# A change to a kernel

A Trainium2 kernel in Tile. Each change is traced through the code before it is run; then its result is given, and at the end why.

## The inputs

From the reference program:

~~~python
D_MODEL = 1024
BATCH = 1
SEQ = 1024
DEPTH = 1
D_MIX = D_MODEL
EPS = 1e-6
NEG = -1e30
FORCE = 1e6
F_FLOOR = 1e-30
NSA_HEADS = 8
NSA_KV_GROUPS = 2
NSA_HD = 64
CMP_LEN = 32
CMP_STRIDE = 16
CMP_HID = 256
SEL_BLOCK = 64
SEL_TOPK = 16
SEL_QBLOCK = 32
WINDOW = 512
WIN_QBLOCK = 128
HG_HEADS = 4
HG_DK = 128
HG_DV = 128
HG_CHUNK = 64
D_FF = 2752
NSA_WIDTH = NSA_HEADS * NSA_HD
HG_WIDTH = HG_HEADS * HG_DV
KV_W = NSA_KV_GROUPS * NSA_HD
IN_SIZES = (NSA_WIDTH, KV_W, KV_W, KV_W, KV_W, KV_W, KV_W, NSA_HEADS * 3,
            HG_HEADS * HG_DK, HG_HEADS * HG_DK, HG_WIDTH, HG_WIDTH)
IN_COLS = sum(IN_SIZES)
IN_SPLITS = tuple(int(v) for v in np.cumsum(IN_SIZES)[:-1])
kernel_name = "hymba_nsa_hgrn2_macaron_alibi"
_drawn_inputs = setup_inputs
def setup_inputs(seed: int = 0) -> dict:
    key = jax.random.key(seed)
    ks = jax.random.split(key, 20)
    nrm = lambda k, shape, s: jax.random.normal(k, shape, jnp.float32) * s
    gain = lambda k, shape: 1.0 + 0.02 * jax.random.normal(k, shape, jnp.float32)
    L = DEPTH
    return {
        "x": jax.random.normal(ks[0], (BATCH, SEQ, D_MODEL), jnp.float32),
        "ffn1_norm": gain(ks[1], (L, D_MODEL)),
        "ffn1_w_gu": nrm(ks[2], (L, D_MODEL, 2 * D_FF), D_MODEL ** -0.5),
        "ffn1_w_down": nrm(ks[3], (L, D_FF, D_MODEL), D_FF ** -0.5),
        "mix_norm": gain(ks[4], (L, D_MODEL)),
        "w_in": nrm(ks[5], (L, D_MODEL, IN_COLS), D_MODEL ** -0.5),
        "cmp_pos_k": nrm(ks[6], (L, CMP_LEN, NSA_HD), 0.02),
        "cmp_pos_v": nrm(ks[7], (L, CMP_LEN, NSA_HD), 0.02),
        "cmp_k_w1": nrm(ks[8], (L, CMP_LEN * NSA_HD, CMP_HID), (CMP_LEN * NSA_HD) ** -0.5),
        "cmp_k_w2": nrm(ks[9], (L, CMP_HID, NSA_HD), CMP_HID ** -0.5),
        "cmp_v_w1": nrm(ks[10], (L, CMP_LEN * NSA_HD, CMP_HID), (CMP_LEN * NSA_HD) ** -0.5),
        "cmp_v_w2": nrm(ks[11], (L, CMP_HID, NSA_HD), CMP_HID ** -0.5),
        "hgrn_lower_bound": nrm(ks[12], (L, HG_HEADS * HG_DK), 0.1),
        "hgrn_out_norm": gain(ks[13], (L, HG_DV)),
        "w_out": nrm(ks[14], (L, D_MIX, D_MODEL), D_MIX ** -0.5),
        "ffn2_norm": gain(ks[15], (L, D_MODEL)),
        "ffn2_w_gu": nrm(ks[16], (L, D_MODEL, 2 * D_FF), D_MODEL ** -0.5),
        "ffn2_w_down": nrm(ks[17], (L, D_FF, D_MODEL), D_FF ** -0.5),
        "final_norm": gain(ks[18], (D_MODEL,)),
    }
def setup_inputs(seed=0):
    import zlib
    import numpy as np
    out = dict(_drawn_inputs(seed))
    spreads = {}
    factors = {'ffn1_norm': 5.719,
     'mix_norm': 4.62,
     'cmp_pos_k': 200.0,
     'cmp_pos_v': 200.0,
     'hgrn_out_norm': 19.886,
     'ffn2_norm': 21.707,
     'final_norm': 24.589}
    for name, (base, spread) in spreads.items():
        noise = np.random.default_rng([zlib.crc32(name.encode()), seed]).standard_normal(out[name].shape)
        drawn = base * np.exp(spread * noise) if base else spread * noise
        out[name] = __import__('jax').numpy.asarray(drawn.astype(out[name].dtype))
    for name, factor in factors.items():
        out[name] = (out[name] * factor).astype(out[name].dtype)
    return out
~~~

## The kernel

This version passes the check below. Parts that the changes do not touch are left out, as marked.

~~~python
import math
from contextlib import ExitStack
import numpy as np
import concourse.bass as bass
import concourse.tile as tile
from concourse import mybir
F32 = mybir.dt.float32
F32R = mybir.dt.float32r
I32 = mybir.dt.int32
U8 = mybir.dt.uint8
BF = mybir.dt.bfloat16
AF = mybir.ActivationFunctionType
OP = mybir.AluOpType
PSUM = bass.MemoryType.PSUM
DRAM = bass.MemoryType.DRAM
S, D, FF = 1024, 1024, 2752
NT = S // 128
KT = D // 128
EPS = 1e-6
MAGIC = float(0x5F3759DF)
def gu_cols(j):
    n = min(128, FF - j * 128)
    return [(j * 128, j * 128 + n), (FF + j * 128, FF + j * 128 + n)]
GU = {j: gu_cols(j) for j in range(22)}
WIN = {"c": [(512, 768)], "v": [(896, 1024), (1152, 1304)], "k": [(768, 896), (1024, 1152)]}
# ... lines 26 to 28 left out
TILED = {"ffn1_w_gu": GU, "w_in": WIN, "ffn2_w_gu": GU}
def offsets(spec):
    at, o = {}, 0
    for k, cols in spec.items():
        n = sum(b - a for a, b in cols)
        at[k] = o, n
        o += n * D
    return at
def tiled(w, spec):
    out = []
    for cols in spec.values():
        t = np.concatenate([w[:, a:b] for a, b in cols], axis=1)
        out.append(t.reshape(KT, 128, -1).transpose(1, 0, 2).reshape(-1))
    return np.concatenate(out)
def layout(inputs):
    a = {k: np.asarray(v) for k, v in inputs.items()}
    for k, spec in TILED.items():
        a[k] = tiled(a[k][0], spec)
    a["xt"] = a["x"][0].T.copy()
    a["gt"] = np.concatenate([a[k][0].reshape(KT, 128).T for k in ("ffn1_norm", "mix_norm", "ffn2_norm")], axis=1)
    for k in ("ffn1_norm", "mix_norm", "ffn2_norm"):
        del a[k]
    return {k: np.ascontiguousarray(v) for k, v in a.items()}
class Net:
    def __init__(self, tc, ins, out):
        self.tc, self.nc, self.i, self.out = tc, tc.nc, ins, out
        self.n = 0
        self.off = {k: offsets(spec) for k, spec in TILED.items()}
    def wsrc(self, name, key):
        o, n = self.off[name][key]
        return self.i[name][o:o + n * D].rearrange("(p k c) -> p k c", p=128, k=KT)
    def nm(self, s):
        self.n += 1
        return f"{s}_{self.n}"
    def consts(self, ctx):
        tc, nc = self.tc, self.nc
        c = self.cp = ctx.enter_context(tc.tile_pool(name="const", bufs=1))
        it = c.tile([128, 128], F32, name="iota")
        nc.gpsimd.iota(it[:], pattern=[[1, 128]], base=0, channel_multiplier=-1,
                       allow_small_or_imprecise_dtypes=True)
        self.jp = it
        self.ident = c.tile([128, 128], F32, name="ident")
        nc.vector.tensor_scalar(self.ident[:], it[:], 0.0, None, op0=OP.is_equal)
    def load_gain(self, ap):
        self.gb = self.cp.tile([128, D], F32, name=self.nm("gb"), tag="gb")
        self.nc.sync.dma_start(out=self.gb[:], in_=ap.to_broadcast([128, D]))
    def load_gains_t(self):
        self.gt = self.cp.tile([128, 3 * KT], F32, name="gt")
        self.nc.scalar.dma_start(out=self.gt[:], in_=self.i["gt"])
    def banks(self, ctx, **tags):
        self.ps = ctx.enter_context(self.tc.tile_pool(name=self.nm("ps"), bufs=1, space=PSUM, reuse_waits="tile"))
        self.tags = tags
    def bank(self, tag="a"):
        return self.ps.tile([128, 512], F32, name=self.nm("b"), tag=tag, bufs=self.tags[tag])
    def split(self, hi, lo, src, hi_eng="pool", lo_eng="dve"):
        nc = self.nc
        if hi_eng == "pool":
            nc.gpsimd.tensor_scalar(out=hi, in0=src, scalar1=1.0, scalar2=1.0, op0=OP.mult, op1=OP.mult)
        else:
            nc.scalar.activation(out=hi, in_=src, func=AF.Copy)
        eng = nc.gpsimd if lo_eng == "pool" else nc.vector
        eng.tensor_tensor(out=lo, in0=src, in1=hi.bitcast(F32), op=OP.subtract)
    def mm3(self, ps, wh, wl, xh, xl, first, last):
        mm = self.nc.tensor.matmul
        mm(ps, wh, xh, start=first, stop=False)
        mm(ps, wh, xl, start=False, stop=False)
        mm(ps, wl, xh, start=False, stop=last)
    def rsqrt(self, pool, ss, n, count, tag):
        nc = self.nc
        t = pool.tile([128, 4 * n], F32, name=self.nm(tag), tag=tag, bufs=4)
        v, u, y, a = (t[:, i * n:(i + 1) * n] for i in range(4))
        nc.vector.tensor_scalar(out=v, in0=ss, scalar1=1.0 / count, scalar2=EPS, op0=OP.mult, op1=OP.add)
        nc.vector.tensor_scalar(out=y.bitcast(I32), in0=v.bitcast(I32), scalar1=-0.5, scalar2=MAGIC,
                                op0=OP.mult, op1=OP.add)
        nc.vector.tensor_scalar(out=u, in0=v, scalar1=-0.5, scalar2=None, op0=OP.mult)
        for _ in range(3):
            if n == 1:
                nc.vector.scalar_tensor_tensor(out=a, in0=y, scalar=y, in1=u, op0=OP.mult, op1=OP.mult)
            else:
                nc.vector.tensor_tensor(out=a, in0=y, in1=y, op=OP.mult)
                nc.vector.tensor_tensor(out=a, in0=a, in1=u, op=OP.mult)
            nc.vector.scalar_tensor_tensor(out=y, in0=a, scalar=1.5, in1=y, op0=OP.add, op1=OP.mult)
        return y
    def normT(self, pool, xh, xl, h, half, tag, gi, each=False):
        nc = self.nc
        ss = pool.tile([128, 4], F32, name=self.nm("ss4"), tag="ss4", bufs=2)
        xs, r = [], []
        for i in range(4):
            junk = pool.tile([128, D], BF, name=self.nm("jk"), tag="jk", bufs=1)
            nc.scalar.activation(out=junk[:], in_=h[half * 4 + i][:], func=AF.Square, accum_out=ss[:, i:i + 1])
            if each:
                r.append(self.rsqrt(pool, ss[:, i:i + 1], 1, D, "rs"))
        if not each:
            y = self.rsqrt(pool, ss[:], 4, D, "rs4")
            r = [y[:, i:i + 1] for i in range(4)]
        for i in range(4):
            xn = pool.tile([128, D], F32, name=self.nm("xn"), tag="xn", bufs=4)
            nc.vector.tensor_scalar(xn[:], h[half * 4 + i][:], r[i], None, op0=OP.mult)
            xs.append(xn)
        for kt in range(KT):
            b = self.bank(tag)
            for i in range(4):
                nc.tensor.transpose(b[:, i * 128:(i + 1) * 128], xs[i][:, kt * 128:(kt + 1) * 128], self.ident[:])
            g = self.gt[:, gi * KT + kt:gi * KT + kt + 1]
            hi = xh[kt // 2][half][:, kt % 2, :]
            nc.scalar.activation(out=hi, in_=b[:], func=AF.Copy, scale=g)
            nc.vector.scalar_tensor_tensor(out=xl[kt // 2][half][:, kt % 2, :], in0=b[:], scalar=g,
                                           in1=hi.bitcast(F32), op0=OP.mult, op1=OP.subtract)
    def normR(self, pool, h, half, ones, R, hr):
        nc = self.nc
        ss = pool.tile([128, 4], F32, name=self.nm("ss4"), tag="ss4", bufs=2)
        for i in range(4):
            junk = pool.tile([128, D], BF, name=self.nm("jk"), tag="jk", bufs=1)
            nc.scalar.activation(out=junk[:], in_=h[half * 4 + i][:], func=AF.Square, accum_out=ss[:, i:i + 1])
        y = self.rsqrt(pool, ss[:], 4, D, "rs4")
        b = self.bank("b")
        for i in range(4):
            dg = pool.tile([128, 128], F32, name=self.nm("dg"), tag="dg", bufs=2)
            nc.vector.tensor_scalar(dg[:], self.ident[:], y[:, i:i + 1], None, op0=OP.mult)
            nc.tensor.matmul(b[:, i * 128:(i + 1) * 128], ones, dg[:], start=True, stop=True)
        nc.scalar.activation(out=R[:, half * 512:half * 512 + 512], in_=b[:], func=AF.Copy)
        nc.vector.tensor_scalar(hr[:, half * 4:half * 4 + 4], y, 0.5, None, op0=OP.mult)
    def splitT(self, raw, X, kt, half, gi):
        nc = self.nc
        kp, e = kt // 2, kt % 2
        nc.sync.dma_start(out=raw[:, e, :], in_=self.i["xt"][kt * 128:kt * 128 + 128, half * 512:half * 512 + 512])
        g = self.gt[:, gi * KT + kt:gi * KT + kt + 1]
        hi = X[0][kp][half][:, e, :]
        nc.scalar.activation(out=hi, in_=raw[:, e, :], func=AF.Copy, scale=g)
        nc.vector.scalar_tensor_tensor(out=X[1][kp][half][:, e, :], in0=raw[:, e, :], scalar=g,
                                       in1=hi.bitcast(F32), op0=OP.mult, op1=OP.subtract)
    def warm(self, p):
        nc = self.nc
        z = p.tile([128, D], BF, name="z", tag="jk", bufs=1)
        nc.vector.memset(z[:, :520], 0.0)
        nc.scalar.activation(out=z[:, 514:515], in_=z[:, 512:513], func=AF.Copy)
        b = self.bank("b")
        for _ in range(9):
            nc.tensor.matmul(b[:], z[:, 128:256], z[:, :512], start=True, stop=True)
    def xt_tiles(self, pool, halves=(0, 1), kps=range(4)):
        t = [[[None, None] for _ in range(4)] for _ in range(2)]
        for half in halves:
            for kp in kps:
                for hl in range(2):
                    t[hl][kp][half] = pool.tile([128, 2, 512], F32R, name=self.nm("xT"), tag="xT", bufs=16)
        return t
    def wtile(self, pool, name, key, todo=None):
        nc, W = self.nc, self.WW
        src = self.wsrc(name, key)
        n = src.shape[2]
        h = pool.tile([128, KT, W], F32R, name=self.nm("wh"), tag="wh", bufs=2)
        l = pool.tile([128, KT, W], F32R, name=self.nm("wl"), tag="wl", bufs=2)
        raw = [pool.tile([128, 4, W], F32, name=self.nm("wr"), tag="wr", bufs=2) for _ in range(2)]
        def part(k0, m, *how):
            k = slice(k0, k0 + m)
            r = raw[k0 // 4][:, k0 % 4:k0 % 4 + m, :n]
            nc.sync.dma_start(out=r, in_=src[:, k])
            self.split(h[:, k, :n], l[:, k, :n], r, *how)
        if todo is None:
            for kh in range(2):
                part(kh * 4, 4)
        else:
            todo += [part]
        return [[t[:, kt, :n] for kt in range(KT)] for t in (h, l)]
    def wpages(self, c):
        h, l = [], []
        for kp in range(4):
            raw = self.ap.tile([128, 2, 256], F32, name=self.nm("wr"), tag="kr", bufs=4)
            self.nc.sync.dma_start(out=raw[:], in_=c[kp * 256:(kp + 1) * 256, :].rearrange("(k p) c -> p k c", p=128))
            th, tl = (self.qp.tile([128, 2, 256], F32R, name=self.nm("wq"), tag="qa", bufs=16) for _ in range(2))
            self.split(th[:], tl[:], raw[:])
            h += [th[:, 0, :], th[:, 1, :]]
            l += [tl[:, 0, :], tl[:, 1, :]]
        return h, l
    def gemm_fm(self, ps, w, c0, n, x, half):
        for kt in range(KT):
            self.mm3(ps, w[0][kt][:, c0:c0 + n], w[1][kt][:, c0:c0 + n],
                     x[0][kt // 2][half][:, kt % 2, :], x[1][kt // 2][half][:, kt % 2, :],
                     kt == 0, kt == KT - 1)
    def gemm_fm2(self, ps0, ps1, w, x, half):
        for kt in range(KT):
            for i, ps in enumerate((ps0, ps1)):
                c = slice(i * 128, i * 128 + 128)
                self.mm3(ps, w[0][kt][:, c], w[1][kt][:, c],
                         x[0][kt // 2][half][:, kt % 2, :], x[1][kt // 2][half][:, kt % 2, :],
                         kt == 0, kt == KT - 1)
    def ffn(self, pool, wp, h, x, name, first, order=range(NT), norm=None, njt=22, chunk=2):
        nc = self.nc
        w_down = self.i[name + "_w_down"][0]
        halves = (order[0] // 4, 1 - order[0] // 4)
        for j0 in range(0, njt, chunk):
            js = list(range(j0, min(j0 + chunk, njt)))
            HT = {}
            DW = {}
            w = dict(first) if j0 == 0 else {}
            for half, j in [(half, j) for half in halves for j in js] if j0 == 0 else \
                    [(half, j) for j in js for half in halves]:
                n = min(128, FF - j * 128)
                if j not in w:
                    w[j] = self.wtile(wp, name + "_w_gu", j)
                if 1:
                    g = self.bank()
                    if n == 128:
                        u = self.bank()
                        if norm and j == 0:
                            self.gemm_fm2(g[:], u[:], w[j], x, half)
                        else:
                            self.gemm_fm(g[:], w[j], 0, 128, x, half)
                            self.gemm_fm(u[:], w[j], 128, 128, x, half)
                        u = u[:]
                    else:
                        self.gemm_fm(g[:], w[j], 0, 128, x, half)
                        u = g[64:128, :]
                    sg = pool.tile([128, 512], F32, name=self.nm("sg"), tag="sg", bufs=2)
                    gs = g[:n]
                    if norm:
                        gs = sg[:n]
                        nc.vector.tensor_tensor(out=gs, in0=g[:n], in1=norm[0][:n, half * 512:half * 512 + 512], op=OP.mult)
                    nc.scalar.activation(out=sg[:n], in_=gs, func=AF.Silu)
                    nc.vector.tensor_tensor(out=sg[:n], in0=u, in1=sg[:n], op=OP.mult)
                    hh = pool.tile([128, 512], F32R, name=self.nm("hh"), tag="ht", bufs=8)
                    hl = n == 128 and pool.tile([128, 512], F32R, name=self.nm("hl"), tag="ht", bufs=8)
                    if n == 128:
                        self.split(hh[:], hl[:], sg[:], "act")
                    else:
                        nc.scalar.activation(out=hh[:64], in_=sg[:64], func=AF.Copy)
                        nc.vector.tensor_tensor(out=hh[64:], in0=sg[:64], in1=hh[:64].bitcast(F32), op=OP.subtract)
                    HT[j, half] = hh, hl
            for ch in range(2):
                for j in js:
                    n = min(128, FF - j * 128)
                    raw = pool.tile([128, 512], F32, name=self.nm("dr"), tag="dr", bufs=3)
                    for e in range(0, 128, n):
                        nc.sync.dma_start(out=raw[e:e + n], in_=w_down[j * 128:j * 128 + n, ch * 512:(ch + 1) * 512])
                    dh = pool.tile([128, 512], F32R, name=self.nm("dh"), tag="dw", bufs=8)
                    dl = pool.tile([128, 512], F32R, name=self.nm("dl"), tag="dw", bufs=8)
                    self.split(dh[:], dl[:], raw[:])
                    DW[j, ch] = dh, dl
            for tt in order:
                for ch in range(2):
                    b = self.bank("b")
                    c0 = (tt % 4) * 128
                    for j in js:
                        n = min(128, FF - j * 128)
                        hh, hl = HT[j, tt // 4]
                        dh, dl = DW[j, ch]
                        mm = nc.tensor.matmul
                        if hl:
                            mm(b[:], hl[:, c0:c0 + 128], dh[:], start=(j == js[0]), stop=False)
                        mm(b[:], hh[:, c0:c0 + 128], dh[:], start=not hl and j == js[0], stop=False)
                        mm(b[:], hh[:n, c0:c0 + 128], dl[:n], start=False, stop=(j == js[-1]))
                    hv = h[tt][:, ch * 512:(ch + 1) * 512]
                    nc.vector.scalar_tensor_tensor(out=hv, in0=b[:], scalar=norm[1][:, tt:tt + 1] if norm else 0.5, in1=hv, op0=OP.mult, op1=OP.add)
    def gemm_tm(self, ps, w, n, x, tt):
        half, c0 = tt // 4, (tt % 4) * 128
        for kt in range(KT):
            xh = x[0][kt // 2][half][:, kt % 2, c0:c0 + 128]
            xl = x[1][kt // 2][half][:, kt % 2, c0:c0 + 128]
            wh, wl = w[0][kt][:, :n], w[1][kt][:, :n]
            mm = self.nc.tensor.matmul
            mm(ps, xh, wh, start=kt == 0, stop=False)
            mm(ps, xh, wl, start=False, stop=False)
            mm(ps, xl, wh, start=False, stop=kt == KT - 1)
    def mixer_consts(self, tp):
        nc, c = self.nc, self.cp
        tmp = tp.tile([128, 4, 128], F32, name="ctmp", tag="sg", bufs=2)
        ti, tj, xf, up = (tmp[:, i, :] for i in range(4))
        ti, tj = ti.bitcast(I32), tj.bitcast(I32)
        nc.gpsimd.iota(ti, pattern=[[0, 128]], base=0, channel_multiplier=1)
        nc.gpsimd.iota(tj, pattern=[[1, 128]], base=0, channel_multiplier=0)
        nc.vector.tensor_tensor(out=ti, in0=ti, in1=tj, op=OP.bitwise_xor)
        nc.vector.tensor_copy(out=xf, in_=ti)
        nc.vector.tensor_scalar(up, self.jp[:], 0.0, None, op0=OP.is_gt)
        nc.vector.tensor_tensor(out=xf, in0=xf, in1=up, op=OP.mult)
        self.lev = []
        for l in range(5):
            m = 1 << l
            nc.vector.tensor_scalar(up, xf, float(m), None, op0=OP.is_ge)
            k = c.tile([128, 128], U8, name=f"lev{l}")
            nc.vector.scalar_tensor_tensor(out=k[:], in0=xf, scalar=float(2 * m), in1=up,
                                           op0=OP.is_lt, op1=OP.mult)
            self.lev.append(k)
        lb = c.tile([128, 4], F32, name="lb")
        nc.sync.dma_start(out=lb[:], in_=self.i["hgrn_lower_bound"].rearrange("o (h d) -> d (o h)", d=128))
        e = c.tile([128, 4], F32, name="lbe")
        r = c.tile([128, 4], F32, name="lbr")
        nc.vector.tensor_tensor(out=e[:], in0=lb[:], in1=lb[:], op=OP.subtract)
        nc.scalar.activation(out=e[:], in_=e[:], func=AF.Exp)
        nc.vector.reciprocal(out=r[:], in_=e[:])
        nc.vector.tensor_tensor(out=e[:], in0=e[:], in1=r[:], op=OP.mult)
        self.lb = c.tile([128, 4], F32, name="lbv")
        self.lb1 = c.tile([128, 4], F32, name="lb1")
        nc.vector.tensor_tensor(out=self.lb[:], in0=e[:], in1=e[:], op=OP.subtract)
        nc.vector.tensor_scalar(self.lb1[:], self.lb[:], -1.0, 1.0, op0=OP.mult, op1=OP.add)
        self.onorm = c.tile([128, 1], F32, name="onorm")
        nc.sync.dma_start(out=self.onorm[:], in_=self.i["hgrn_out_norm"].rearrange("o d -> d o"))
    def hgrn_proj(self, p, wp, x, hh):
        nc = self.nc
        w = self.wtile(wp, "w_in", ("qf", hh))
        u = [{}, {}]
        for half in range(2):
            t = u[half]
            b = self.bank()
            self.gemm_fm(b[:], w, 0, 128, x, half)
            q = t["q"] = p.tile([128, 512], F32, name=self.nm("q"), tag="qfk", bufs=12)
            nc.scalar.activation(out=q[:], in_=b[:], func=AF.Sigmoid)
            nc.vector.tensor_tensor(out=q[:], in0=b[:], in1=q[:], op=OP.mult)
            b = self.bank()
            self.gemm_fm(b[:], w, 128, 128, x, half)
            f = t["f"] = p.tile([128, 512], F32, name=self.nm("f"), tag="qfk", bufs=12)
            k = t["k"] = p.tile([128, 512], F32, name=self.nm("k"), tag="qfk", bufs=12)
            nc.scalar.activation(out=f[:], in_=b[:], func=AF.Sigmoid)
            nc.scalar.activation(out=k[:], in_=b[:], func=AF.Sigmoid, scale=-1.0)
            nc.vector.tensor_scalar(f[:], f[:], self.lb1[:, hh:hh + 1], self.lb[:, hh:hh + 1], op0=OP.mult, op1=OP.add)
            nc.vector.tensor_scalar(f[:], f[:], 1e-30, None, op0=OP.max)
            nc.vector.tensor_scalar(k[:], k[:], self.lb1[:, hh:hh + 1], None, op0=OP.mult)
        w = self.wtile(wp, "w_in", ("vg", hh))
        for half in range(2):
            t = u[half]
            v = t["v"] = p.tile([128, 4, 128], F32, name=self.nm("v"), tag="vg", bufs=8)
            g = t["g"] = p.tile([128, 4, 128], F32, name=self.nm("g"), tag="vg", bufs=8)
            for c in range(4):
                b = self.bank()
                self.gemm_tm(b[:, :256], w, 256, x, half * 4 + c)
                nc.scalar.activation(out=g[:, c, :], in_=b[:, 128:256], func=AF.Sigmoid)
                nc.vector.tensor_tensor(out=g[:, c, :], in0=b[:, 128:256], in1=g[:, c, :], op=OP.mult)
                nc.scalar.activation(out=v[:, c, :], in_=b[:, 0:128], func=AF.Copy)
        return u
    def hgrn_unit(self, p, t, half, state, mo):
# ... lines 358 to 360 left out
        A = p.tile([128, 4, 128], F32, name=self.nm("A"), tag="A", bufs=2)
        ft = p.tile([128, 512], F32, name=self.nm("ft"), tag="ft", bufs=2)
        def score(m=128):
            b = self.bank("b")
            for c in range(4):
                if m < 32 or m == 128:
                    s = slice(c * 128, c * 128 + 128)
                    mm(b[:, s], k[:, s], q[:, s], start=True, stop=True)
                else:
                    for o in range(0, 128, 2 * m):
                        s = slice(c * 128 + o, c * 128 + o + m)
                        t = slice(c * 128 + o + m, c * 128 + o + 2 * m)
                        mm(b[o:o + m, t], k[:, s], q[:, t], start=True, stop=True)
            return b[:].rearrange("p (c t) -> p c t", c=4)
        bc = lambda m: m[:, None, :].to_broadcast([128, 4, 128])
        b = score()
        nc.vector.tensor_tensor(out=q[:], in0=q[:], in1=f[:], op=OP.mult)
        nc.vector.tensor_tensor(out=A[:], in0=b, in1=bc(self.ident), op=OP.mult)
        F, o = f[:], 0
        for l in range(7):
# ... lines 381 to 389 left out
            if m < 32:
                nc.vector.copy_predicated(out=A[:], mask=bc(self.lev[l]), data=b)
            else:
                for i in range(0, 128, 2 * m):
                    sl = slice(i, i + m), slice(None), slice(i + m, i + 2 * m)
                    nc.scalar.activation(out=A[sl], in_=b[sl], func=AF.Copy)
            F = ft[:, o:o + n]
            o += n
        b = self.bank("b")
        for c in range(4):
            s = slice(c * 128, c * 128 + 128)
            nc.tensor.transpose(b[:, s], k[:, s], self.ident[:])
        KTt = p.tile([128, 4, 128], F32, name=self.nm("KT"), tag="KT", bufs=2)
        nc.scalar.activation(out=KTt[:], in_=b[:].rearrange("p (c t) -> p c t", c=4), func=AF.Copy)
        nst = 4 if half == 0 else 3
        ub = self.bank("b")
        for c in range(nst):
            mm(ub[:, c * 128:c * 128 + 128], KTt[:, c, :], v[:, c, :], start=True, stop=True)
        sts = [state]
        for c in range(nst):
            ns = p.tile([128, 128], F32, name=self.nm("st"), tag="st", bufs=8)
            us = ub[:, c * 128:c * 128 + 128]
            if sts[-1] is None:
                nc.vector.tensor_copy(out=ns[:], in_=us)
            else:
                nc.vector.scalar_tensor_tensor(out=ns[:], in0=sts[-1][:], scalar=F[:, c:c + 1], in1=us,
                                               op0=OP.mult, op1=OP.add)
            sts.append(ns)
        ob = self.bank("b")
        for c in range(4):
            s = slice(c * 128, c * 128 + 128)
            mm(ob[:, s], A[:, c, :], v[:, c, :], start=True, stop=sts[c] is None)
            if sts[c] is not None:
                mm(ob[:, s], q[:, s], sts[c][:], start=False, stop=True)
        o4 = f[:].rearrange("p (c t) -> p c t", c=4)
        ss = p.tile([128, 4], F32, name=self.nm("ss"), tag="hss", bufs=2)
        for c in range(4):
            nc.scalar.activation(out=o4[:, c, :], in_=ob[:, c * 128:c * 128 + 128], func=AF.Square,
                                 accum_out=ss[:, c:c + 1])
        r = self.rsqrt(p, ss[:], 4, 128, "hr")
        for c in range(4):
            nc.vector.scalar_tensor_tensor(out=o4[:, c, :], in0=ob[:, c * 128:c * 128 + 128], scalar=r[:, c:c + 1],
                                           in1=g[:, c, :], op0=OP.mult, op1=OP.mult)
        b = self.bank("b")
        for c in range(4):
            nc.tensor.transpose(b[:, c * 128:c * 128 + 128], o4[:, c, :], self.ident[:])
        nc.scalar.activation(out=mo[:], in_=b[:], func=AF.Copy, scale=self.onorm[:, 0:1])
        return sts[-1]
    def compress(self, p, sp, w, x):
# ... lines 439 to 441 left out
        for s in range(2):
            r = p.tile([128, 1024], F32, name=self.nm("cr"), tag="cr", bufs=2)
            for half in range(2):
                b = self.bank()
                self.gemm_fm(b[:], w, s * 128, 128, x, half)
                nc.scalar.activation(out=r[:, half * 512:half * 512 + 512], in_=b[:], func=AF.Copy)
            raw.append(r)
        pos = p.tile([32, 128], F32, name="pos")
        nc.sync.dma_start(out=pos[0:16, :], in_=self.i["cmp_pos_k"][0].rearrange("(i l) d -> i (l d)", l=2))
        nc.sync.dma_start(out=pos[16:32, :], in_=self.i["cmp_pos_v"][0].rearrange("(i l) d -> i (l d)", l=2))
        b = self.bank("b")
        nc.tensor.transpose(b[:, :32], pos[:], self.ident[:32, :32])
        posT = p.tile([128, 32], F32, name="posT")
        nc.vector.tensor_copy(out=posT[:], in_=b[:, :32])
        self.kch = sp.tile([128, 2, 64], F32R, name="kch")
        self.kcl = sp.tile([128, 64], F32R, name="kcl")
        self.vcm = sp.tile([64, 2, 64], F32, name="vcm")
        nc.vector.tensor_scalar(self.kch[:, :, 63], self.ident[:, 0:2], 0.0, None, op0=OP.mult)
        nc.vector.tensor_scalar(self.kcl[:, 63:64], self.ident[:, 0:1], 0.0, None, op0=OP.mult)
        for s in range(2):
            w1 = self.i["cmp_v_w1" if s else "cmp_k_w1"][0].rearrange("(i p) c -> p i c", p=128)
            w2 = self.i["cmp_v_w2" if s else "cmp_k_w2"][0].rearrange("(m p) c -> p m c", p=128)
            w2t = p.tile([128, 2, 64], F32, name=self.nm("w2"), tag="w2", bufs=2)
            nc.sync.dma_start(out=w2t[:], in_=w2)
            fl = p.tile([128, 16, 2, 63], F32, name=self.nm("fl"), tag="fl", bufs=1)
# ... lines 467 to 476 left out
            for i in range(0, 16, 2):
                w1t = p.tile([128, 2, 256], F32, name=self.nm("w1"), tag="w1", bufs=4)
# ... lines 479 to 483 left out
            hid = p.tile([128, 2, 126], F32, name=self.nm("hid"), tag="hid", bufs=2)
            for m in range(2):
                nc.scalar.activation(out=hid[:, m, :], in_=hb[m][:, :126], func=AF.Gelu_apprx_tanh)
            if s == 0:
# ... lines 488 to 490 left out
                for g in range(2):
# ... lines 492 to 494 left out
                    nc.vector.tensor_tensor(out=self.kcl[g * 64:g * 64 + 64, :63], in0=src,
                                            in1=self.kch[0:64, g, :63].bitcast(F32), op=OP.subtract)
            else:
                b = self.bank("b")
                for g in range(2):
                    for m in range(2):
# ... lines 501 to 504 left out
    def att_proj_kv(self, p, wp, x):
        nc = self.nc
        w = self.wtile(wp, "w_in", "v")
        self.vraw = p.tile([128, 8, 256], F32, name="vraw")
        self.gate = p.tile([128, 8, 24], F32, name="gate")
        for tt in range(8):
            b = self.bank()
            self.gemm_tm(b[:, :280], w, 280, x, tt)
            nc.scalar.activation(out=self.vraw[:, tt, :], in_=b[:, :256], func=AF.Copy)
            nc.scalar.activation(out=self.gate[:, tt, :], in_=b[:, 256:280], func=AF.Sigmoid)
        w = self.wtile(wp, "w_in", "k")
        self.kraw = [[None, None], [None, None]]
        for s in range(2):
            for half in range(2):
                b = self.bank()
                self.gemm_fm(b[:], w, s * 128, 128, x, half)
                r = p.tile([128, 512], F32, name=self.nm("kr"), tag="kr", bufs=4)
                nc.scalar.activation(out=r[:], in_=b[:], func=AF.Copy)
                self.kraw[s][half] = r
    def att_proj_q(self, p, wp, x):
        nc = self.nc
        self.QA = {}
        for g in range(2):
            w = self.wtile(wp, "w_in", ("q", g))
            for half in range(2):
                for m in range(2):
                    b = self.bank()
                    self.gemm_fm(b[:], w, m * 128, 128, x, half)
                    for e in range(2):
                        h = g * 4 + m * 2 + e
                        sc = 2.0 ** (h - 2)
                        t = p.tile([128, 512], F32R, name=self.nm("qa"), tag="qa", bufs=16)
                        hi = t[g * 64:g * 64 + 64, :]
                        lo = t[64 - g * 64:128 - g * 64, :]
                        src = b[e * 64:e * 64 + 64, :]
                        nc.scalar.activation(out=hi, in_=src, func=AF.Copy, scale=sc)
                        nc.vector.scalar_tensor_tensor(out=lo, in0=src, scalar=sc, in1=hi.bitcast(F32),
                                                       op0=OP.mult, op1=OP.subtract)
                        self.QA[h, half] = t
    def att_tables(self, p):
        nc = self.nc
        d = self.cp.tile([128, 1024], F32, name="dsel", tag="gb")
# ... lines 547 to 551 left out
        d = p.tile([128, 640], F32, name="dwin")
# ... lines 553 to 559 left out
        d = p.tile([128, 120], F32, name="dcmp")
# ... lines 561 to 568 left out
    def att_kv(self, p):
        nc = self.nc
        self.KA = {}
        self.KL = {}
        self.evac = 0
        for s in range(2):
            for half in range(2):
                self.KL[s, half] = p.tile([128, 512], F32R, name=self.nm("kl"), tag="kl", bufs=4)
        for g in range(2):
            pb = slice(g * 64, g * 64 + 64)
            for half in range(2):
                for s in range(2):
                    r = self.kraw[s][half][pb, :]
                    ka = self.KA[s, g, half] = p.tile([128, 512], F32R, name=self.nm("ka"), tag="ka", bufs=8)
                    nc.scalar.activation(out=ka[pb, :], in_=r, func=AF.Copy)
                    nc.vector.tensor_copy(out=ka[64 - g * 64:128 - g * 64, :], in_=r)
                    nc.vector.tensor_tensor(out=self.KL[s, half][pb, :], in0=r, in1=ka[pb, :].bitcast(F32),
                                            op=OP.subtract)
    def att_soft(self, p, g, qb, hh):
        nc = self.nc
        mm = nc.tensor.matmul
        h = g * 4 + hh
        slope = 2.0 ** -(h + 1)
        qa = self.QA[h, qb // 4]
        qc = slice((qb % 4) * 128, (qb % 4) * 128 + 128)
        rows = slice(g * 64, g * 64 + 64)
        P1 = self.xp.tile([128, 1024], F32, name=self.nm("P"), tag="xT", bufs=16)
        P2 = p.tile([128, 704], F32, name=self.nm("P2"), tag="P2", bufs=8)
        st = p.tile([128, 12], F32, name=self.nm("sm"), tag="sm", bufs=8)
        lo = max(0, qb - 4)
        def seg(ka, kl, w, dst, tab, mi):
            b = self.bank()
            mm(b[:, :w], qa[:, qc], ka, start=True, stop=False)
            mm(b[:, :w], qa[rows, qc], kl, start=False, stop=True)
            br, j = mi
            out = st[:, br:br + 1] if j == 0 else st[:, 9 + br:10 + br]
            nc.vector.tensor_tensor_reduce(out=dst, in0=b[:, :w], in1=tab, op0=OP.add, op1=OP.max, scale=slope,
                                           scalar=-3.0e38 if j == 0 else st[:, br:br + 1], accum_out=out)
            return out
        mx = []
        for br, s in ((1, 0), (2, 1)):
            k0 = 0 if s == 0 else lo
            j = 0
            for half in range(2):
# ... lines 613 to 617 left out
                if s == 0:
                    dst, tab = P1[:, a * 128:e * 128], self.dsel[:, 896 + (a - qb) * 128:896 + (e - qb) * 128]
                else:
                    dst = P2[:, (a - lo) * 128:(e - lo) * 128]
                    tab = self.dwin[:, 512 + (a - qb) * 128:512 + (e - qb) * 128]
                m = seg(self.KA[s, g, half][:, kc], self.KL[s, half][rows, kc], w, dst, tab, (br, j))
                j += 1
            mx.append((br, m))
        m = seg(self.kch[:, g, :], self.kcl[rows, :], 64, P2[:, 640:704], self.dcmp[:, 56 - 8 * qb:120 - 8 * qb], (0, 0))
        mx.append((0, m))
        for br, m in mx:
            nc.vector.tensor_scalar(st[:, 3 + br:4 + br], m, -1.0, None, op0=OP.mult)
# ... lines 630 to 638 left out
    def att_pv(self, p, g, qb, Ps, M):
# ... lines 640 to 646 left out
        O = self.bank("o")
        parts = 0
        for n, (i, c, w, v) in enumerate(blocks):
            if n * 4 >= parts * len(blocks):
                parts += 1
                yield
            b = self.bank("b")
            for hh in range(4):
                nc.tensor.transpose(b[:w, hh * 128:hh * 128 + 128], Ps[hh][i][:, c:c + w], self.ident[:])
            t = p.tile([128, 512], F32, name=self.nm("pt"), tag="pt", bufs=5)
            self.evac += 1
            if self.evac % 5 < 3:
                nc.scalar.activation(out=t[:w], in_=b[:w], func=AF.Copy)
            else:
                nc.vector.tensor_copy(out=t[:w], in_=b[:w])
            pb = slice(n % 2 * 64, n % 2 * 64 + 64)
            mm(O[pb], v, t[:w], start=n < 2, stop=n >= len(blocks) - 2, tile_position=(0, n % 2 * 64))
        tmp = p.tile([64, 4, 128], F32, name=self.nm("ot"), tag="ot", bufs=2)
        nc.scalar.activation(out=tmp[:], in_=O[64:128].rearrange("p (h q) -> p h q", h=4), func=AF.Copy)
        nc.vector.tensor_tensor(out=tmp[:], in0=O[0:64].rearrange("p (h q) -> p h q", h=4), in1=tmp[:], op=OP.add)
        qc = slice((qb % 4) * 128, (qb % 4) * 128 + 128)
        half = qb // 4
        for e in range(2):
            o = [M[hl][g][half][e * 64:e * 64 + 64, :, qc] for hl in range(2)]
            t = tmp[:, e::2, :]
            nc.gpsimd.tensor_scalar(out=o[0], in0=t, scalar1=1.0, scalar2=1.0, op0=OP.mult, op1=OP.mult)
            nc.vector.tensor_tensor(out=o[1], in0=t, in1=o[0].bitcast(F32), op=OP.subtract)
def body(ctx, tc, ins, out):
    nc = tc.nc
    net = Net(tc, ins, out)
    net.consts(ctx)
    net.WW = 280
    x = ins["x"][0]
    hspill = ctx.enter_context(tc.tile_pool(name="spill", bufs=1, space=DRAM)).tile([S, D], F32, name="hspill")
    pool = lambda c, name, side=None: c.enter_context(tc.tile_pool(name=name, bufs=1, side=side, reuse_waits="tile"))
    def banks(c=[None], **tags):
        if c[0] is not None:
            c[0].close()
        c[0] = ExitStack()
        net.banks(c[0], **tags)
        return c[0]
    banks(a=4, b=4)
    xp = net.xp = pool(ctx, "xp")
    cw = ExitStack()
    wp = pool(cw, "wp1")
    with ExitStack() as cf:
        hp = pool(cf, "h1", "right")
        np_ = pool(cf, "n1", "right")
        pp = pool(cf, "f1", "right")
        h = [hp.tile([128, D], F32, name=f"h{tt}") for tt in range(NT)]
        ld = lambda tt: nc.sync.dma_start(out=h[tt][:], in_=x[tt * 128:(tt + 1) * 128, :])
        X = net.xt_tiles(xp)
        net.load_gains_t()
        net.warm(np_)
        R = net.cp.tile([128, D], F32, name="R", tag="gb")
        hr = net.cp.tile([128, NT], F32, name="hr")
        ones = np_.tile([128, 128], F32, name="ones")
        nc.gpsimd.memset(ones[:], 1.0)
        raws = lambda: [np_.tile([128, 2, 512], F32, name=net.nm("xn"), tag="xn", bufs=4) for _ in range(4)]
        raw, todo = raws(), []
        w = {0: net.wtile(wp, "ffn1_w_gu", 0, todo)}
        for kt in range(KT):
            net.splitT(raw[kt // 2], X, kt, 0, 0)
            if kt % 2 == 0:
                todo[0](kt, 2, "act")
        w[1] = net.wtile(wp, "ffn1_w_gu", 1)
        for tt in range(4):
            ld(tt)
        net.normR(np_, h, 0, ones[:], R, hr)
        raw = raws()
        for kt in range(KT):
            net.splitT(raw[kt // 2], X, kt, 1, 0)
        for tt in range(4, NT):
            ld(tt)
        net.normR(np_, h, 1, ones[:], R, hr)
        net.ffn(pp, wp, h, X, "ffn1", w, norm=(R, hr))
        net.mixer_consts(pp)
        wc = net.wtile(wp, "w_in", "c")
        X = net.xt_tiles(xp)
        for half in range(2):
            net.normT(np_, X[0], X[1], h, half, "ab"[half], 1)
        for tt in range(NT):
            nc.sync.dma_start(out=hspill[tt * 128:(tt + 1) * 128, :], in_=h[tt][:])
    mohg = {}
    with ExitStack() as cm:
        mop = pool(cm, "mo", "right")
        sp = pool(cm, "small", "right")
        ap_ = net.ap = pool(cm, "att", "right")
        with cw:
            with ExitStack() as cc:
                net.compress(pool(cc, "cmp", "right"), sp, wc, X)
            with ExitStack() as ch:
                hg = pool(ch, "hg", "right")
                for hh in range(4):
                    u = net.hgrn_proj(hg, wp, X, hh)
                    st = None
                    for half in range(2):
                        mohg[hh, half] = mop.tile([128, 512], F32, name=f"mohg{hh}{half}")
                        st = net.hgrn_unit(hg, u[half], half, st, mohg[hh, half])
                net.att_proj_kv(ap_, wp, X)
            qp = net.qp = pool(cm, "q", "right")
            net.att_proj_q(qp, wp, X)
            kp = pool(cm, "k", "right")
            net.att_kv(kp)
        banks(a=4, b=3, o=1)
        M = [[[None, None] for _ in range(4)] for _ in range(2)]
        def m_tiles(kp, half):
            t = net.xt_tiles(xp, (half,), (kp,))
            for hl in range(2):
                M[hl][kp][half] = t[hl][kp][half]
        with ExitStack() as ca:
            sp2 = pool(ca, "soft")
            net.att_tables(sp2)
            pv = None
            for g in range(2):
                for qb in (0, 7, 1, 6, 2, 5, 4, 3):
                    Ps = []
                    for hh in range(4):
                        Ps.append(net.att_soft(sp2, g, qb, hh))
                        if pv:
                            next(pv, None)
# ... lines 768 to 777 left out
        for half in (1, 0):
            for kp in range(2):
                m_tiles(2 + kp, half)
                for e in range(2):
                    net.split(M[0][2 + kp][half][:, e, :], M[1][2 + kp][half][:, e, :], mohg[2 * kp + e, half][:],
                              ("act", "pool")[e])
        hp = pool(ctx, "h2")
        order = (4, 5, 6, 7, 0, 1, 2, 3)
        h = [None] * NT
        for tt in order:
            h[tt] = hp.tile([128, D], F32, name=f"g{tt}")
            nc.sync.dma_start(out=h[tt][:], in_=hspill[tt * 128:(tt + 1) * 128, :])
        for cq in range(4):
            for tt in order:
                b = net.bank()
                net.gemm_tm(b[:, :256], w, 256, M, tt)
                hv = h[tt][:, cq * 256:cq * 256 + 256]
                nc.vector.tensor_tensor(out=hv, in0=b[:, :256], in1=hv, op=OP.add)
                if tt == order[0] and cq < 3:
                    w2 = net.wpages(wo[cq + 1])
            w = w2
    np_ = pool(ctx, "n2", "right")
    X = net.xt_tiles(xp, (1, 0))
    net.normT(np_, X[0], X[1], h, 1, "b", 2)
    pp = pool(ctx, "f2", "right")
    wp = pool(ctx, "wp3")
    net.WW = 256
    w0 = net.wtile(wp, "ffn2_w_gu", 0)
    net.normT(np_, X[0], X[1], h, 0, "b", 2)
    net.ffn(pp, wp, h, X, "ffn2", {0: w0}, order)
    net.load_gain(ins["final_norm"][None, :])
    for tt in order:
        ss = pp.tile([128, 2], F32, name=net.nm("ss"), tag="ss", bufs=4)
        y = np_.tile([128, D], F32, name=net.nm("y"), tag="xn", bufs=4)
        for ch in range(2):
            c = slice(ch * 512, ch * 512 + 512)
            junk = np_.tile([128, 512], BF, name=net.nm("jk"), tag="jk", bufs=1)
            nc.scalar.activation(out=junk[:], in_=h[tt][:, c], func=AF.Square, accum_out=ss[:, ch:ch + 1])
            nc.gpsimd.tensor_tensor(out=y[:, c], in0=h[tt][:, c], in1=net.gb[:, c], op=OP.mult)
        nc.vector.tensor_tensor(out=ss[:, 0:1], in0=ss[:, 0:1], in1=ss[:, 1:2], op=OP.add)
        r = net.rsqrt(pp, ss[:, 0:1], 1, D, "rs")
        for ch in range(2):
            c = slice(ch * 512, ch * 512 + 512)
            nc.scalar.activation(out=y[:, c], in_=y[:, c], func=AF.Copy, scale=r)
            nc.sync.dma_start(out=out[0, tt * 128:(tt + 1) * 128, c], in_=y[:, c])
    banks.__defaults__[0][0].close()
def kernel(**inputs):
# ... lines 825 to 828 left out
    for name, a in layout(inputs).items():
        arrays[f"in_{name}_dram"] = a
        ins[name] = nc.dram_tensor(f"in_{name}_dram", a.shape, mybir.dt.from_np(a.dtype), kind="ExternalInput").ap()
    out = nc.dram_tensor("out_0_dram", (1, S, D), F32, kind="ExternalOutput").ap()
# ... lines 833 to 838 left out
~~~

## The check

Each version is built for the chip and then run in the instruction-level simulator with its race detector on. The run must end, and the outputs must be finite and agree with the reference within bounds. A version can fail by a data race, a semaphore race, a deadlock, NaN or inf, wrong values, a read of memory that it has not written, or a refusal by the build. The simulator fills memory that was never written with NaN and refuses most reads of bytes that still belong to an earlier tile. Tile gives a tile its slot at its first write; tiles of one tag take their slots in the order in which the code first writes them, while other ready work may be reordered; a deadlock over slots is found when the kernel is built.

## Change 1, to the kernel above

~~~diff
--- before.py
+++ after.py
@@ -141,7 +141,7 @@
             junk = pool.tile([128, D], BF, name=self.nm("jk"), tag="jk", bufs=1)
             nc.scalar.activation(out=junk[:], in_=h[half * 4 + i][:], func=AF.Square, accum_out=ss[:, i:i + 1])
         y = self.rsqrt(pool, ss[:], 4, D, "rs4")
-        b = self.bank("b")
+        b = self.bank("ba"[half])
         for i in range(4):
             dg = pool.tile([128, 128], F32, name=self.nm("dg"), tag="dg", bufs=2)
             nc.vector.tensor_scalar(dg[:], self.ident[:], y[:, i:i + 1], None, op0=OP.mult)
@@ -221,39 +221,46 @@
             HT = {}
             DW = {}
             w = dict(first) if j0 == 0 else {}
-            for half, j in [(half, j) for half in halves for j in js] if j0 == 0 else \
-                    [(half, j) for j in js for half in halves]:
+            def evac(j, half, g, u):
                 n = min(128, FF - j * 128)
-                if j not in w:
-                    w[j] = self.wtile(wp, name + "_w_gu", j)
-                if 1:
-                    g = self.bank()
-                    if n == 128:
-                        u = self.bank()
+                sg = pool.tile([128, 512], F32, name=self.nm("sg"), tag="sg", bufs=2)
+                if norm:
+                    nc.vector.tensor_tensor(out=sg[:n], in0=g, in1=norm[0][:n, half * 512:half * 512 + 512], op=OP.mult)
+                    g = sg[:n]
+                nc.scalar.activation(out=sg[:n], in_=g, func=AF.Silu)
+                nc.vector.tensor_tensor(out=sg[:n], in0=u, in1=sg[:n], op=OP.mult)
+                hh = pool.tile([128, 512], F32R, name=self.nm("hh"), tag="ht", bufs=8)
+                hl = n == 128 and pool.tile([128, 512], F32R, name=self.nm("hl"), tag="ht", bufs=8)
+                if n == 128:
+                    self.split(hh[:], hl[:], sg[:], "act")
+                else:
+                    nc.scalar.activation(out=hh[:64], in_=sg[:64], func=AF.Copy)
+                    nc.vector.tensor_tensor(out=hh[64:], in0=sg[:64], in1=hh[:64].bitcast(F32), op=OP.subtract)
+                HT[j, half] = hh, hl
+            for jh in [[(j, half) for j in js] for half in halves] if j0 == 0 else \
+                    [[(j, half)] for j in js for half in halves]:
+                later = []
+                for j, half in jh:
+                    if j not in w:
+                        w[j] = self.wtile(wp, name + "_w_gu", j)
+                    tag = "b" if norm and j0 == 0 and half == halves[1] else "a"
+                    g = self.bank(tag)
+                    if FF - j * 128 < 128:
+                        self.gemm_fm(g[:], w[j], 0, 128, x, half)
+                        g, u = g[:64], g[64:]
+                    else:
+                        u = self.bank(tag)
                         if norm and j == 0:
                             self.gemm_fm2(g[:], u[:], w[j], x, half)
                         else:
                             self.gemm_fm(g[:], w[j], 0, 128, x, half)
                             self.gemm_fm(u[:], w[j], 128, 128, x, half)
-                        u = u[:]
-                    else:
-                        self.gemm_fm(g[:], w[j], 0, 128, x, half)
-                        u = g[64:128, :]
-                    sg = pool.tile([128, 512], F32, name=self.nm("sg"), tag="sg", bufs=2)
-                    gs = g[:n]
-                    if norm:
-                        gs = sg[:n]
-                        nc.vector.tensor_tensor(out=gs, in0=g[:n], in1=norm[0][:n, half * 512:half * 512 + 512], op=OP.mult)
-                    nc.scalar.activation(out=sg[:n], in_=gs, func=AF.Silu)
-                    nc.vector.tensor_tensor(out=sg[:n], in0=u, in1=sg[:n], op=OP.mult)
-                    hh = pool.tile([128, 512], F32R, name=self.nm("hh"), tag="ht", bufs=8)
-                    hl = n == 128 and pool.tile([128, 512], F32R, name=self.nm("hl"), tag="ht", bufs=8)
-                    if n == 128:
-                        self.split(hh[:], hl[:], sg[:], "act")
-                    else:
-                        nc.scalar.activation(out=hh[:64], in_=sg[:64], func=AF.Copy)
-                        nc.vector.tensor_tensor(out=hh[64:], in0=sg[:64], in1=hh[:64].bitcast(F32), op=OP.subtract)
-                    HT[j, half] = hh, hl
+                        g, u = g[:], u[:]
+                    later.append((j, half, g, u))
+                if norm and j0 == 0:
+                    norm[2](half)
+                for a in later:
+                    evac(*a)
             for ch in range(2):
                 for j in js:
                     n = min(128, FF - j * 128)
@@ -712,14 +719,12 @@
         w[1] = net.wtile(wp, "ffn1_w_gu", 1)
         for tt in range(4):
             ld(tt)
-        net.normR(np_, h, 0, ones[:], R, hr)
         raw = raws()
         for kt in range(KT):
             net.splitT(raw[kt // 2], X, kt, 1, 0)
         for tt in range(4, NT):
             ld(tt)
-        net.normR(np_, h, 1, ones[:], R, hr)
-        net.ffn(pp, wp, h, X, "ffn1", w, norm=(R, hr))
+        net.ffn(pp, wp, h, X, "ffn1", w, norm=(R, hr, lambda half: net.normR(np_, h, half, ones[:], R, hr)))
         net.mixer_consts(pp)
         wc = net.wtile(wp, "w_in", "c")
         X = net.xt_tiles(xp)
~~~

### Trace

1. Hunks in order, contents only.
   - `normR`: PSUM tag becomes `"ba"[half]`, so "b" for half 0 and "a" for half 1.
   - `ffn`: evacuation moves into `evac(j, half, g, u)`. It touches tags "sg" (2 slots) and "ht" (8 slots), PSUM g and u, and `norm[0]`.
   - `ffn` loop: for `j0 == 0` all js of one half are multiplied first, `norm[2](half)` is called when `norm` is set, then `evac` runs. With `norm`, the second half takes tag "b". Later chunks use one-element groups.
   - `body`: the two `normR` calls go, and `norm` becomes a triple with a lambda over `np_, h, ones, R, hr`.

2. Python structure. `jh` iterates `[[(0,h0),(1,h0)],[(0,h1),(1,h1)]]` for chunk 0, and `[[(2,0)],[(2,1)],[(3,0)],[(3,1)]]` for chunk 2. `later.append((j, half, g, u))` matches `evac(*a)`. `evac` closes over `HT` of the same trip and is only called in that trip; `n` is its own local. The down loop recomputes `n` itself, so losing the outer `n` harms nothing. `norm[0]` is still R and `norm[1]` still hr. With `norm=None` in ffn2, `"b" if norm and ...` gives "a", and `norm[2]` is guarded.

3. Does PSUM tag "a" (4 slots) suffice in ffn1, chunk 0, half 0? The tiles are g0, u0, g1, u1: exactly 4, all held until `evac`. `normR(0)` runs between the multiplies and `evac`. It asks for `self.bank("b")`, not "a". Had it asked for "a", the fifth tile would wait on evacuations that wait on R; the index `"ba"[0]` avoids that.

4. Tag "b" (4 slots). First writes in order: the `warm` bank, the `normR(0)` bank, then g0, u0, g1, u1 of half 1, then the down banks.
   - g0 and u0 take the two untouched slots.
   - g1 needs the `warm` bank back, whose only accessors are nine matmuls.
   - u1 needs the `normR(0)` bank back, whose last reader is `nc.scalar.activation(out=R[...], in_=b[:])`. That needs h[0..3], `rsqrt` and the four ones/dg matmuls, none of which depends on half 1.
   
   All four are then held until `evac` of half 1.

5. `normR(1)` asks for "a". Its slot comes from `evac(0, 0, ...)`, which reads R columns 0:512, written by `normR(0)`. So the chain is normR(0), evac half 0, normR(1), evac half 1, down banks in "b". Every arrow points forward. Could a half 1 matmul take "b" before `normR(0)` does and starve it? Tiles of one tag are first written in code order, and `normR(0)` precedes those banks in the code. The next "a" tile, g of j=2, also comes after `normR(1)` in order. No cycle appears.

6. SBUF rings along that chain.
   - "ht": 2 js × 2 halves × 2 = 8 tiles in chunk 0, equal to 8 slots. No reuse is needed before the down products.
   - "sg": 2 slots. Each is finished by the split's reads, which need only "ht" space.
   - "wh"/"wl": 2 each, with w[0] and w[1] live over both halves, as before; w[2] waits for half 1's j=0 multiplies, which need only "b" banks.
   - "jk" (1 slot), "dg" (2), "ss4" (2): each user is short-lived. `z` in "jk" is read by `warm` matmuls before any junk tile replaces it.
   - "xn": `raws()` takes 4 then 4 again. The second set waits for `splitT` of half 0, and `normR` takes none of this tag.

7. Reads against writes. R halves: `norm[0][:n, half * 512:half * 512 + 512]` in `evac` is first reached after `norm[2](half)` for that same half, so columns 0:512 exist for half 0 and 512:1024 for half 1. Chunks from j0=2 on find both. `hr`: columns 0:4 and 4:8 are written by both calls before the down loop reads `norm[1][:, tt:tt + 1]`. h: `normR(1)` squares h[4..7] before chunk 0's down loop adds into them, in program order, and Tile carries the dependency. `ones` has its memset before ffn. `X` half 1 is filled by `splitT` calls that still precede ffn.

8. Is the raw x used for the squares unchanged? `ld(tt)` for all eight tiles is issued before ffn, and no update of h occurs before the two `normR` calls. The row scale is therefore the same number as before.

9. The short block. j=21: `FF - 2688 = 64 < 128`, so `g, u = g[:64], g[64:]`. The right side is evaluated first, so u is partitions 64:128 of the original bank. `evac` gets n=64: `sg[:64]`, `g` of 64 rows, `norm[0][:64]`. `hl` is False and the `hh[64:]` write follows. Shapes agree with the removed code's `g[:n]` and `g[64:128, :]`.

10. Operand legality. The product reads one PSUM input (`g`) and one SBUF input; `u` with `sg` likewise. The Trainium skill's PSUM page allows VectorE at most one tensor input from PSUM, and both instructions hold to that. No GpSimd operand comes from PSUM: the split reads `sg`.

11. Accumulation groups. `gemm_fm2` in "b" for half 1 interleaves two groups, but g and u are separate [128,512] fp32 tiles of 2 KiB, so each has its own bank. The PSUM page says that `first_mm` clears only its own bank's bits. In `normR` each 128-column slice is one start-and-stop matmul, so clearing the bits of neighbouring slices loses no data. Bank contents left by earlier tiles are overwritten with `start`.

12. ffn2, banks a=4, b=4. `order[0] // 4 = 1`, so halves = (1, 0). Chunk 0, half 1: g0, u0, g1, u1 fill all 4 "a" slots, and nothing else asks for "a" before `evac`. Half 0 then reuses them after evacuation. w0 and w[1] fill the 2 "wh" slots, each needed by both halves. No "b" is used until the down products, after `normT(..., 0, "b", 2)`. This fits with no spare slot and needs none. Does `evac` need a fifth bank? It calls no `bank`.

13. SBUF space. No tile shape, tag or slot count is added, and the pools are opened in the same order, so totals stay equal. Lines of `body`, `normT` and `kernel` are partly left out; the changed region is printed whole.

14. Weighing. The riskiest new access is `evac`'s read of R while four "a" banks are held. It is closed by `b = self.bank("ba"[half])`, which sends half 0's broadcast to "b" and half 1's to the already drained "a", and by `norm[2](half)` standing before the `evac` loop. The residual risk is a slot deadlock at full PSUM occupancy, and the counts in steps 3 to 5 and 12 leave no cycle. The forecast is that the version passes with the same arithmetic.

Verdict before the run: it passes the check (chance of passing: 94 in 100).

### Result

The version passed the check.

## Why change 1 passed

A near version deadlocked:

~~~text
DeadlockException: Deadlock detected!
Tile dsel_8371 (needed by I-8372, InstIota from kernel.py::554) is waiting for a slot of tag 'gb' of pool 'const' (bufs=1); all of that tag's slots are held by R_122.
Tile dg_69_498 (needed by I-499, InstTensorScalarPtr from kernel.py::147) is waiting for a slot of tag 'dg' of pool 'n1' (bufs=2); all of that tag's slots are held by dg_67_492, dg_68_495.
Tile dr_142_944 (needed by I-945, InstDMACopy from kernel.py::269) is waiting for a slot of tag 'dr' of pool 'f1' (bufs=3); all of that tag's slots are held by dr_133_926, dr_136_932, dr_139_938.
[cut]
~~~

From that version to this one:

~~~diff
--- before.py
+++ after.py
@@ -142,5 +142,5 @@
             nc.scalar.activation(out=junk[:], in_=h[half * 4 + i][:], func=AF.Square, accum_out=ss[:, i:i + 1])
         y = self.rsqrt(pool, ss[:], 4, D, "rs4")
-        b = self.bank("b")
+        b = self.bank("ba"[half])
         for i in range(4):
             dg = pool.tile([128, 128], F32, name=self.nm("dg"), tag="dg", bufs=2)
~~~

The tightest place is chunk 0 of ffn1, half 1. Its `g` and `u` for j=0 and j=1 take tag "b", which has 4 slots. All 4 stay held until `evac`, which multiplies by R columns 512:1024. Those columns come from `norm[2](half)`, that is `normR` of half 1, called after the multiplies. `b = self.bank("ba"[half])` sends that call to "a", whose slots half 0's `evac` frees. Half 0 is the mirror case: four "a" tiles are held and `normR` uses "b".

The near version differs only in `self.bank("b")`. There `normR` of half 1 needs a fifth "b" slot, while the four holders wait for R. Its matmuls cannot start, so the first two `dg` tiles are never released. This fits `dg_69_498` waiting while `dg_67_492` and `dg_68_495` fill the 2 slots. R therefore stays live, which fits `dsel_8371` waiting for `R_122` in "gb". The `dr` wait likely follows, since chunk 0's down products never run. The "b" wait itself is not among the printed lines of the cut message, so that link is read from the code. The rule comes from the stated slot behaviour and the code: a tile needed to release a full tag must not come from that tag.

The trace in hindsight. The forecast was right. Step 5 decided it: `normR` of half 1 takes an "a" slot from half 0's `evac`, and the chain runs forward. Step 3 worked out the fifth-tile deadlock for half 0 only; the mirror case in "b", which the near version met, is implied by steps 4 and 5 and not spelled out. Recounted: 4 "a" tiles, 4 "b" tiles, 8 "ht" tiles for 8 slots. Step 13 is false in one side remark: it lists `normT` among the parts with lines left out, but `normT` is printed whole; nothing in the forecast rests on it. The pass settles the doubt in step 14 about a deadlock at full PSUM occupancy. It settles nothing about a chip run, which is not run.

To carry over. When evacuations are deferred behind a helper that produces their operand, count the PSUM tiles held at the helper's call for each half, and check that the helper's own bank comes from a tag that can free a slot without those evacuations.
